# A change to a kernel

A Trainium2 kernel in raw Bass. Each change is traced through the code before it is run; then its result is given, and at the end why.

## The inputs

From the reference program:

~~~python
D_MODEL = 1024
BATCH = 1
SEQ = 256
DEPTH = 2
CHUNK = 64
Q_BLOCK = 128
EPS = 1e-6
MAX_OFFSET = 4096
HG_HEADS = 4
HG_DK = 128
HG_DV = 128
HG_WIDTH = HG_HEADS * HG_DV
MLA_HEADS = 8
MLA_NOPE = 64
MLA_ROPE = 32
MLA_V = 64
MLA_Q_LORA = 384
MLA_KV_LORA = 256
MLA_DQK = MLA_NOPE + MLA_ROPE
MLA_WIDTH = MLA_HEADS * MLA_V
ROPE_BASE = 10000.0
N_EXPERTS = 16
N_GROUPS = 4
EXPERTS_PER_GROUP = N_EXPERTS // N_GROUPS
TOPK_GROUPS = 1
TOP_K = 2
D_EXPERT = 512
IN_SIZES = (HG_HEADS * HG_DK,
            HG_HEADS * HG_DK,
            HG_HEADS * HG_DV,
            HG_WIDTH,
            MLA_Q_LORA,
            MLA_KV_LORA,
            MLA_ROPE,
            2 * D_MODEL)
IN_COLS = int(sum(IN_SIZES))
IN_SPLITS = tuple(int(v) for v in np.cumsum(IN_SIZES)[:-1])
LEFT_CHUNKS = 8
BAND_CHUNKS = LEFT_CHUNKS + 1
N_HEADS = 16
HEAD_DIM = D_MODEL // N_HEADS
REL_CLIP = 128
LRU_WIDTH = ((4 * D_MODEL // 3 + 127) // 128) * 128
N_LRU_BLOCKS = 16
LRU_C = 8.0
def setup_inputs(seed=0):
    out = dict(first_inputs(seed))
    for name, value in second_inputs(seed + 1).items():
        if name != "x":
            out[name + "_2"] = value
    return out
def setup_inputs(seed=0):
    import zlib
    import numpy as np
    out = dict(_drawn_inputs(seed))
    spreads = {}
    factors = {'norm1_g': 4.376,
     'hg_lb_logits': 4.016,
     'hg_norm_g': 3.82,
     'q_norm_g': 4.455,
     'kv_norm_g': 5.911,
     'final_g': 2.854,
     'lru_gate_a_b_2': 8.0,
     'lru_gate_x_b_2': 8.0,
     'kv_norm_g_2': 6.421,
     'kv_ada_b_2': 8.0,
     'k_norm_g_2': 8.0,
     'q_norm_g_2': 8.0,
     'rel_bias_2': 3.052}
    for name, (base, spread) in spreads.items():
        noise = np.random.default_rng([zlib.crc32(name.encode()), seed]).standard_normal(out[name].shape)
        drawn = base * np.exp(spread * noise) if base else spread * noise
        out[name] = __import__('jax').numpy.asarray(drawn.astype(out[name].dtype))
    for name, factor in factors.items():
        out[name] = (out[name] * factor).astype(out[name].dtype)
    return out
~~~

## The kernel

This version passes the check below. Parts that the changes do not touch are left out, as marked.

~~~python
from contextlib import ExitStack
import numpy as np
import concourse.bass as bass
from concourse import mybir
ALU = mybir.AluOpType
ACT = mybir.ActivationFunctionType
AX = mybir.AxisListType.X
F32 = mybir.dt.float32
F32R = mybir.dt.float32r
I32 = mybir.dt.int32
P = 128
D = 1024
T = 256
KT = D // P
TT = T // P
EPS = 1e-6
HH, DK = 4, 128
# ... lines 18 to 20 left out
NE, NG, DE = 16, 4, 512
# ... lines 22 to 28 left out
SLOTS, SLOT = 6, 4096
MIX_SLOTS = SLOTS - 1
PARTS, PART = 4, 1024
MODS = 6 * KT
AU = MODS * P // 512
EARLY = 4
LATE = AU - EARLY
# ... lines 36 to 49 left out
    at = 0
# ... lines 51 to 57 left out
NCOLS = _cols()
N1G, HGN, QNG, KVNG, N2G, LP = 0, 8, 12, 15, 17, 25
CONST = {}
def _const():
    at = 0
# ... lines 63 to 67 left out
NCONST = _const()
# ... lines 69 to 76 left out
RING = [0, 1, "ada0", "ada1", 2, "ada2", 3, "ada3", 4, "ada4", 5, "ada5", 6, "ada6", 7, "ada7", 8, "ada8", 9, 10, 11,
        "ada9", "ada10", "ada11", 12, 13, 14, 15]
AT = {u: i for i, u in enumerate(RING)}
# ... lines 80 to 83 left out
STATIC_IN = [len(range(s, len(RING), MIX_SLOTS)) for s in range(MIX_SLOTS)] + [0]
PER_LAYER = STATIC_IN
# ... lines 86 to 94 left out
        self.sem, self.names, self.n, self.given = sem, names, len(names), 0
    def one(self, name):
        assert self.names[self.given % self.n] == name, (self.names[self.given % self.n], name)
        self.given += 1
        return 1
    def at(self, name, turn=0):
        return turn * self.n + self.names.index(name) + 1
class Turns(Steps):
    def __init__(self, sem, names, first):
        super().__init__(sem, names)
        self.first = first
    def one(self, name):
        assert self.names[self.given % self.n] == name, (self.names[self.given % self.n], name)
        self.given += 1
        return 1
    def at(self, name, turn=0):
        return turn * self.n + (self.first + self.names.index(name) + 1)
FILL = ["hgate0", "hgate1", "cq0", "cq1", "ckv", "kr", "gates0", "gates1", "gates2",
        "gates3", "gates4", "gates5", "gates6", "gates7"]
W_PARTS = [(f"f{i // 2}", 0, P * i, P) for i in range(4)] + [(f"q{i // 2}", 1, P * i, P) for i in range(4)]
# ... lines 115 to 124 left out
def row(j):
# ... lines 126 to 182 left out
def transposed_act(nc, act, bank, PE, AC, l, tag, g, pT):
    act.wait_ge(PE.sem, PE.at(f"{tag}pT{g}", l))
    nc.scalar.activation(pT[:, 512 * g:512 * g + 512], bank(f"{tag}pT{g}")[:, :], ACT.Copy)\
        .then_inc(AC.sem, AC.one(f"{tag}pT{g}"))
def outputs_act(nc, act, bank, PE, AC, l, tag, o):
    for g in range(4):
        act.wait_ge(PE.sem, PE.at(f"{tag}ov{g}", l))
        for j in range(2):
            ins = nc.scalar.activation(o[VD * j:VD * j + VD, g, :],
                                       bank(f"{tag}ov{g}")[0:VD, T * j:T * j + T], ACT.Copy)
# ... lines 193 to 216 left out
def four(name):
    return [f"{name}{g}" for g in range(4)]
# ... lines 219 to 225 stand in the diff
    emptied("f0", "f1", "q0", "q1", "v0", "v1")
    fill = list(FILL)
# ... lines 228 to 234 left out
    s += six("e") + six("pT") + four("ov") + SQ2 + ["norm2", "router"] + four("rows") + SQ0 + ["next norm"]
    return s
# ... lines 237 to 243 stand in the diff
    for job in FILL[8:]:
        s += low(job)
# ... lines 246 to 263 left out
for n in range(NB):
    if n + 2 < NB and BLOCKS[n + 2][1] and pair_of(n + 2) not in PAIRS:
        PAIR_BEHIND[n] = pair_of(n + 2)
    elif n + 1 < NB and not BLOCKS[n][1] and BLOCKS[n][0] % 2 and BLOCKS[n][0] + 1 < NE:
# ... lines 268 to 296 left out
def last_mod_unit(j):
    if j < LATE + AU:
        return ("ada", 2 + (j >= LATE), KT, 0, 512 * (j + EARLY - AU * (j >= LATE)), 512)
# ... lines 300 to 341 left out
def program(nc, xT, positions, cols, consts, ext, w):
    pe1, act1, dve1 = pe_jobs(), act_steps(), dve_steps()
    with ExitStack() as ctx:
        sem = lambda name: ctx.enter_context(nc.semaphore(name))
# ... lines 346 to 348 left out
        ring = ctx.enter_context(nc.sbuf_tensor("ring", [P, SLOTS * SLOT], F32))
# ... lines 350 to 364 left out
        par = sb("par", NCOLS)
        con = sb("con", NCONST)
        posi = sb("posi", T, dt=I32)
        trig = sb("trig", 2 * T)
        lp = sb("lp", LP)
# ... lines 370 to 372 left out
        lbs = sb("lbs", 4 * HH)
        cact = sb("cact", 2 * KT)
# ... lines 375 to 381 left out
        zeros = ctx.enter_context(nc.sbuf_tensor("zeros", [P, 512], mybir.dt.bfloat16))
        lbl = sb("lbl", 2 * HH)
        wr_sb = sb("w_router", KT * NE)
# ... lines 385 to 390 left out
        ring_lo = nc.alloc_sbuf_tensor_at("ring_lo", [P, SLOTS * SLOT], F32R, offset=ring_at)
# ... lines 392 to 422 left out
        hgate = view(mix, 11264 + 16 * T, HH, T)
# ... lines 424 to 439 left out
        cond_now = view(hidden_sb, 0, KT, LATE + 31)
        cond_next = view(hidden_sb, KT * (LATE + 31), KT, EARLY + 31)
# ... lines 442 to 452 left out
        def w_hi(n):
            at = (SLOTS - 1) * SLOT + PART * (n % PARTS)
            return ring_lo[:, at:at + PART].rearrange("p (k c) -> p k c", k=KT)[:, :, 0:W_PARTS[n][3]]
        def w_unit(n, t):
            _, u, c0, width = W_PARTS[n]
            at = AT[u] % MIX_SLOTS * SLOT
            return t[:, at:at + KT * UNITS[u][3]].rearrange("p (k c) -> p k c", k=KT)[:, :, c0:c0 + width]
        def part_hi(j):
            return view(split_w, 2 * PART * (j % PARTS), KT, P)
        def part_lo(j):
            return view(split_w, 2 * PART * (j % PARTS) + PART, KT, P)
        def expert_weights(n):
            b = n % BUFFERS
            return xw if b == 2 else ring[:, 3 * SLOT * b:3 * SLOT * (b + 1)]
# ... lines 467 to 471 left out
        wr = view(wr_sb, 0, KT, NE)
        rbias = sb("router_bias", NE)[:, :]
# ... lines 474 to 476 left out
        sm = small[:, 96:640]
        nmax = [small[:, 96:120], small[:, 256:280]]
# ... lines 479 to 484 stand in the diff
        expert_full = [[sem(f"expert_{n}_{b}_full") for n in ("gate", "up", "down")] for b in range(BUFFERS)]
        cleared = sem("token_rows_cleared")
# ... lines 487 to 490 left out
        P0 = Steps(sem("prologue_pe"), ["row0", "row1", "norm", "row2", "row3", "columns"])
        A0 = Steps(sem("prologue_act"), ["c", "sq", "trig", "lb", "rows"])
        V0 = Steps(sem("prologue_dve"), ["zeros", "condition", "angles", "lb", "mods"])
        first_rows = mix[:, 4096:4608]
        rows_now = rs.rearrange("p a b -> p (a b)")
# ... lines 496 to 501 stand in the diff
        turning = [job for job in pe1 if job[1]]
        bank_of = {n: banks[i % 7] for i, (n, _) in enumerate(turning)}
        before = {n: turning[i - 7] for i, (n, _) in enumerate(turning) if i >= 7}
# ... lines 505 to 514 left out
        p2_, pT2 = [view(mix, 8192, 3072), ring[:, 3 * SLOT:3 * SLOT + 3072]], view(mix, 11264, 3072)
# ... lines 516 to 520 left out
        PR, AR, VR = Steps(sem("lru_pe_done"), [n for n, _ in R_JOBS]), Steps(sem("lru_act_done"), R_ACT), Steps(sem("lru_dve_done"), R_DVE)
        PA, AA, VA = Steps(sem("attn_pe_done"), [n for n, _ in A_JOBS]), Steps(sem("attn_act_done"), A_ACT), Steps(sem("attn_dve_done"), A_DVE)
        MLP = [(Turns(sem(f"mlp{i}_pe_done"), p, 2 * len(p)), Turns(sem(f"mlp{i}_act_done"), a, 2 * len(a)),
                Turns(sem(f"mlp{i}_dve_done"), v, 2 * len(v))) for i, (p, a, v) in enumerate(MLP_STEPS)]
# ... lines 525 to 528 left out
        y_rows = nc.dram_tensor("expert_out_rows", (CAP * (NE + XB), D), F32, kind="Internal").ap()
        R_BASE = [(i < EARLY) + 2 * PER_LAYER[i] for i in range(SLOTS)]
# ... lines 531 to 539 left out
        a_bank, a_old = banks_of(A_JOBS, 8)
        def heads(ap, n):
            return ap.unsqueeze(1).broadcast_to([ap.shape[0], n, ap.shape[1]])
# ... lines 543 to 554 stand in the diff
            def flat_slot(u, n):
# ... lines 556 to 563 stand in the diff
                        if u < EARLY:
                            sp.wait_ge(P0.sem, P0.at(f"row{u}"))
# ... lines 566 to 571 left out
                    else:
                        sp.wait_ge(PE.sem, PE.at(LAST_USE[u - MIX_SLOTS], l))
# ... lines 574 to 576 left out
                    s = u % MIX_SLOTS
                    sp.dma_start(flat_slot(s, width), unit_rows(w[name][at], height * c0, width)).then_inc(ring_full[s], 16)
                matrices = ("w_gate", "w_up", "w_down")
                def load(n, parts, which=None):
                    i, is_extra = BLOCKS[n]
                    for j in parts:
                        to = expert_weights(n)[:, SLOT * j:SLOT * j + SLOT]
                        m = w[matrices[j]][l:l + 1, bass.ds(which[0], 1) if is_extra else slice(i, i + 1)]
# ... lines 585 to 601 left out
                for n in range(BUFFERS, NB):
                    i, is_extra = BLOCKS[n]
                    which = None
                    if is_extra:
                        if i == 0:
                            sp.wait_ge(DV.sem, DV.at("rows of tokens", l))
                        e = sp.value_load(extra[0:1, i:i + 1], min_val=0, max_val=NE - 1)
# ... lines 609 to 615 left out
            for u, unit in enumerate(R_UNITS):
# ... lines 617 to 625 left out
                if len(unit) == 1:
                    sp.dma_start(slot(u, len(BAND), P), w[unit[0]].rearrange("p (n e) -> p n e", e=P))\
                        .then_inc(ring_full[s], 16)
                else:
# ... lines 630 to 632 left out
                    sp.dma_start(flat_slot(u, nk * n), unit_rows(src, at, nk * n)).then_inc(ring_full[s], 16)
            def mlp_units(layer, j, pair, waits):
                s1, s2 = MLP_SLOTS[layer][2 * pair:2 * pair + 2]
                waits(0)
                sp.dma_start(flat_slot(s1, SLOT), w["mlp_w1_2"][layer, bass.ds(j, 1)].rearrange("a p n -> p (a n)"))\
                    .then_inc(ring_full[s1], 16)
                waits(1)
                sp.dma_start(flat_slot(s2, SLOT), w["mlp_w2_2"][layer, bass.ds(j, 1)].rearrange("a p n -> p (a n)"))\
                    .then_inc(ring_full[s2], 16)
# ... lines 642 to 652 left out
            for u, unit in enumerate(A_UNITS):
# ... lines 654 to 660 left out
                if len(unit) == 1:
# ... lines 662 to 664 left out
                    src = bass.AP(rows.tensor, off, [[511, P], [P * 512, NH2], [1, n]])
                    sp.dma_start(slot(s, NH2, n), src).then_inc(ring_full[s], 16)
                else:
                    name, _, nk, _, c0, n = unit
                    sp.dma_start(flat_slot(s, nk * n), unit_rows(w[name][0], D * c0, nk * n)).then_inc(ring_full[s], 16)
# ... lines 670 to 685 left out
        def split_products(pe, out, hi, lo, x_hi, x_lo, start=False, stop=False, **kw):
            pe.matmul(out, hi, x_hi, start=start, stop=False, **kw)
            pe.matmul(out, hi, x_lo, start=False, stop=False, **kw)
            return pe.matmul(out, lo, x_hi, start=False, stop=stop, **kw)
# ... lines 690 to 703 left out
        def _(pe):
            pe.wait_ge(V0.sem, V0.at("zeros"))
            def full(u, l):
                s = AT[u] % MIX_SLOTS
                turn = AT[u] // MIX_SLOTS
                pe.wait_ge(ring_full[s], l * (16 * PER_LAYER[s]) + 16 * ((s < EARLY) + turn + 1))
            def tiles(bank, place, w_ap, c0, nk, rhs, width=P, halfway=None):
                for k in range(nk):
                    if halfway and k == nk // 2:
                        halfway()
# ... lines 714 to 720 stand in the diff
                    ins = pe.matmul(banks[7][g:g + 32, :], cond[:, k, at - j:at - j + 32], unit[:, k, :],
                                    start=(j == 0 and k < 4), stop=(j == n - 1 and k >= 4), skip_group_check=True)
# ... lines 723 to 726 left out
                return ins
            pe.wait_ge(V0.sem, V0.at("condition"))
# ... lines 729 to 734 stand in the diff
                pe.wait_ge(ring_full[u % SLOTS], 16 * (u // SLOTS + 1))
                condition_row(u, slot(u, KT, 512), EARLY, cond_now, LATE - 1).then_inc(P0.sem, P0.one(f"row{u}"))
            pe.wait_ge(A0.sem, A0.at("rows"))
            to_columns(banks[5], first_rows).then_inc(P0.sem, P0.one("columns"))
            for l in range(2):
                def job(name):
                    if name in before:
                        old, by = before[name]
                        who = AC if by == "act" else DV
                        pe.wait_ge(who.sem, who.at(old, l))
# ... lines 745 to 750 left out
                def pair_tiles(name, u, j0, rhs, nk, n=2, halfway=None):
                    b = job(name)
                    for i in range(n):
                        ins = tiles(b, i, slot(AT[u] % MIX_SLOTS, nk, UNITS[u][3]), P * (j0 + i), nk, rhs,
                                    halfway=halfway if i == 0 else None)
                    ins.then_inc(PE.sem, PE.one(name))
                def ada_row(j):
                    full(f"ada{j}", l)
                    cond, at = (cond_now, LATE - 1) if j < LATE else (cond_next, AU - 1)
# ... lines 760 to 770 stand in the diff
                        if k % 4 == 0:
                            pe.wait_ge(DV.sem, DV.at(f"h lo{k // 4}", l))
                        ins = pe.matmul(bank[:, 0:T], hi[:, k, :], hx_lo[:, k, :], start=False, stop=(k == KT - 1))
                    return ins
                def split_tiles(name):
                    b = job(name)
                    for i, n in enumerate(parts_of(name)):
# ... lines 778 to 784 stand in the diff
                                                 hx_hi[:, k, :], hx_lo[:, k, :], start=(k == 0), stop=(k == KT - 1))
                    ins.then_inc(PE.sem, PE.one(name))
                for name in ("f0", "f1", "q0", "q1"):
# ... lines 788 to 790 left out
                for n in parts_of("v1"):
                    pe.wait_ge(DV.sem, DV.at(f"lo{n}", l))
                v_hi = ring_lo[:, (SLOTS - 1) * SLOT:].rearrange("p (j k c) -> p k j c", j=PARTS, k=KT)
                at = AT[2] % MIX_SLOTS * SLOT
                v_lo = ring_lo[:, at:at + SLOT].rearrange("p (k j c) -> p k j c", k=KT, j=PARTS)
                for t in range(TT):
                    b = job(f"v{t}")
                    out = b[:, :].rearrange("p (j c) -> p j c", j=PARTS)
# ... lines 799 to 810 left out
                for i, name in enumerate(MASKED):
                    if i == 0:
                        pe.wait_ge(DV.sem, DV.at("fk", l))
                        pe.wait_ge(AC.sem, AC.at("q1", l))
# ... lines 815 to 817 left out
                    for t in range(TT):
                        b = job(f"{name} t{t}")
                        for h in range(HH):
# ... lines 821 to 826 left out
                for h in range(HH):
# ... lines 828 to 1026 left out
            def unit(u, base):
                s = A_SLOT[u] if base is A_BASE else u % SLOTS
                pe.wait_ge(ring_full[s], 16 * (base[s] + u // SLOTS + 1))
            def r_job(name):
                if name in r_old:
                    old, by = r_old[name]
                    who = AR if by == "act" else VR
                    pe.wait_ge(who.sem, who.at(old))
                return r_bank[name]
            def sum_squares(b, sq, n, A=None, names=None):
                for k in range(n):
                    if names and k % 2 == 0:
                        pe.wait_ge(A.sem, A.at(names[k // 2]))
# ... lines 1040 to 1042 left out
            pe.wait_ge(VR.sem, VR.at("h1 0"))
# ... lines 1044 to 1047 left out
            def lru_input(name, u0, i):
# ... lines 1049 to 1052 left out
                for j in range(min(2, LT - 2 * i)):
                    ins = tiles(b, j, slot(R_AT[u], KT, R_UNITS[R_AT[u]][5]), P * (2 * (i % 2) + j), KT, h_t,
                                halfway=None if u + i + j else lambda: pe.wait_ge(VR.sem, VR.at("h1 1")))
# ... lines 1056 to 1102 left out
            def mlp_pe(layer, h2):
                pe_steps, act_steps_, dve_steps_ = MLP[layer]
                pe.wait_ge(h2.sem, h2.at("h lo1"))
                pe.drain().then_inc(pe_steps.sem, pe_steps.first)
                clear_sums(pe)
                with pe.Fori(0, MLP_TURNS) as e:
                    for m in range(4):
                        pe.wait_ge(act_steps_.sem, act_steps_.at(*[("g3", e - 1), ("g1", e - 1),
                                                                   ("g2", e - 1), ("g0", e)][m]))
                        pe.wait_ge(dve_steps_.sem, dve_steps_.at(f"lo{m}", e))
                        column_part(pe, m, banks[MLP_BANK[m]][:, 0:T])\
                            .then_inc(pe_steps.sem, pe_steps.one(f"part{m}"))
                    for k in range(4):
                        pe.wait_ge(dve_steps_.sem, dve_steps_.at(f"he{k}", e))
                        pe.wait_ge(dve_steps_.sem, dve_steps_.at(f"lo{4 + k}", e))
# ... lines 1118 to 1120 left out
            def a_job(name):
                if name in a_old:
                    old, by = a_old[name]
                    who = AA if by == "act" else VA
                    pe.wait_ge(who.sem, who.at(old))
# ... lines 1126 to 1187 left out
        def _(pool):
            pool.wait_ge(PE.sem, PE.at("cross"))
            pieces = ROWS * D // (P * T)
            pool.dma_start(x_rows.rearrange("r d -> (r d)").rearrange("(p a n) -> p a n", p=P, n=T),
                           heads(as_f32(zeros[:, :]), pieces)).then_inc(cleared, 16)
            pieces = CAP * XB * D // (P * T)
            pool.dma_start(y_rows[CAP * NE:, :].rearrange("r d -> (r d)").rearrange("(p a n) -> p a n", p=P, n=T),
                           heads(as_f32(zeros[:, :]), pieces)).then_inc(cleared, 16)
            for l in range(2):
# ... lines 1197 to 1199 left out
                for i in range(4):
                    pool.indirect_dma_start(x_rows, bass.IndirectOffsetOnAxis(slots[:, i:i + 1], 0), tok[:, i % 2, :],
                                            None).then_inc(scattered, 16)
                pool.wait_ge(scattered, 64 * l + 64)
                def pair_rows(name):
                    r, i = PAIRS.index(name), int(name[2:])
                    if name.startswith("xx"):
                        at = CAP * (NE + i)
# ... lines 1208 to 1210 left out
                def store(n):
                    pool.wait_ge(MA.sem, MA.at(f"out{n}", l))
                    i, is_extra = BLOCKS[n]
                    at = CAP * (NE + i if is_extra else i)
# ... lines 1215 to 1238 left out
                for i in (0, 2, 1, 3):
                    pool.indirect_dma_start(ys[:, i, :], None, y_rows, bass.IndirectOffsetOnAxis(slots[:, i:i + 1], 0))                        .then_inc(ys_full[i % 2], 16)
# ... lines 1241 to 1246 left out
            act.drain()
            return rstd_exp(act, out)
# ... lines 1249 to 1255 stand in the diff
            act.wait_ge(V0.sem, V0.at("angles"))
            act.activation(trig[:, :], mix[:, 0:2 * T], ACT.Sin).then_inc(A0.sem, A0.one("trig"))
            act.wait_ge(V0.sem, V0.at("lb"))
            act.preload_act_table_set(LN_EXP)
            act.activation(lbs[:, 0:2 * HH], lbs[:, 0:2 * HH], ACT.Exp).then_inc(A0.sem, A0.one("lb"))
            act.wait_ge(P0.sem, P0.at("norm"))
# ... lines 1262 to 1267 stand in the diff
                    half = slice(4 * i, 4 * i + 4)
                    act.activation(h_hi[:, half, :], h_t[:, half, :], ACT.Copy).then_inc(A.sem, A.one(f"h hi{i}"))
            for l in range(2):
                def emptied(name, out, func, rows=P, width=512, **kw):
                    act.wait_ge(PE.sem, PE.at(name, l))
                    src = bank_of[name][0:rows, 0:width]
                    if len(out.shape) == 3:
# ... lines 1275 to 1294 stand in the diff
                    emptied(f"q{i}", two(qf, i), ACT.Silu)
                for i in range(2):
                    emptied(f"v{i}", vt[:, i, :], ACT.Copy)
                def fill(name):
# ... lines 1299 to 1303 left out
                    elif name == "kr":
                        act.wait_ge(PE.sem, PE.at(name, l))
# ... lines 1306 to 1312 stand in the diff
                        emptied(name, cq[:, 0:2, :], ACT.Copy)
                    else:
                        emptied(name, ckv, ACT.Copy)
# ... lines 1316 to 1318 left out
                emptied("cross", cross, ACT.Copy, scale=DK ** -0.5)
# ... lines 1320 to 1322 left out
                emptied("o0", two(oraw, 0), ACT.Copy)
                emptied("o1", two(oraw, 1), ACT.Copy)
# ... lines 1325 to 1342 left out
                for i in range(4):
                    emptied(f"q up{i}", q_a[0:DQK, 2 * i:2 * i + 2, :], ACT.Copy, rows=DQK)
                for i in range(4):
                    emptied(f"k up{i}", k_a[0:NOPE, 2 * i:2 * i + 2, :], ACT.Copy, rows=NOPE)
                for i in range(2):
                    emptied(f"v up{i}", v_a[:, i, :], ACT.Copy)
                act.wait_ge(PE.sem, PE.at(f"ada{AU - 1}", l))
                act.wait_ge(DV.sem, DV.at("cn", l))
                act.activation(rows_now, banks[7][:, :], ACT.Copy).then_inc(AC.sem, AC.one("ada rows"))
# ... lines 1352 to 1362 left out
                emptied("router", scores, ACT.Sigmoid, width=TT * NE)
                for i in range(4):
                    emptied(f"rows{i}", tok[:, i // 2, 512 * (i % 2):512 * (i % 2) + 512], ACT.Copy)
                def token_rows(name):
                    act.wait_ge(MP.sem, MP.at(name, l))
                    for j in range(2):
                        ins = act.activation((xxT if name.startswith("xx") else xpT)[:, 4 * j:4 * j + 4, :],
                                             banks[5 + j][:, :].rearrange("p (k n) -> p k n", k=4), ACT.Copy)
# ... lines 1371 to 1376 left out
                def hidden_rows(n):
                    act.wait_ge(MP.sem, MP.at(f"hT{n}", l))
                    act.activation(hTs[n % 2], banks[4][:, 0:256].rearrange("p (j n) -> p j n", j=2), ACT.Copy)\
                        .then_inc(MA.sem, MA.one(f"hT{n}"))
                def expert_out(n):
# ... lines 1382 to 1384 left out
                    act.activation(outs[n % 2], banks[2 + n % 2][:, :], ACT.Copy).then_inc(MA.sem, MA.one(f"out{n}"))
# ... lines 1386 to 1397 left out
                for t in range(TT):
                    act.wait_ge(ys_full[t], l * 32 + 32)
                    act.activation(ys[:, t, :], ys[:, t, :], ACT.Copy, scale=wts[:, t:t + 1])\
                        .then_inc(MA.sem, MA.one(f"y{t}"))
# ... lines 1402 to 1407 stand in the diff
                if len(ready) == 1:
                    act.wait_ge(V.sem, ready[0])
                    act.activation(h_t, x_t, ACT.Square).then_inc(A.sem, A.one(sq[0]))
                else:
                    for i in range(4):
                        act.wait_ge(V.sem, ready[i])
                        act.activation(h_t[:, 2 * i:2 * i + 2, :], x_t[:, 2 * i:2 * i + 2, :], ACT.Square)\
                            .then_inc(A.sem, A.one(sq[i]))
                act.wait_ge(Pj.sem, Pj.at(name))
                rstd(act, bank[name], rs[:, 0, :], D).then_inc(A.sem, A.one(name))
# ... lines 1418 to 1429 left out
            for i in range(6):
                lru_tiles("xr", i, xr[:, :, 3:T + 3], ACT.Copy)
# ... lines 1432 to 1455 left out
            act.activation(cqkv[:, 0:512], banks[7][:, :], ACT.Copy).then_inc(AR.sem, AR.one("mod rows"))
            norm_act(AR, VR, PR, r_bank, SQ2, "norm2", [VR.at(f"out{i}") for i in range(4)])
            round_stream(AR, VR)
            def mlp_act(layer, base):
                pe_steps, act_steps_, dve_steps_ = MLP[layer]
                act.drain().then_inc(act_steps_.sem, act_steps_.first)
                with act.Fori(0, MLP_TURNS // 2) as it:
                    for pair in range(2):
                        e = it * 2 + pair
                        slots = MLP_SLOTS[layer][2 * pair:2 * pair + 2]
                        def round_part(j):
                            pe_turn = e - 1 if j < 4 else e
                            act.wait_ge(pe_steps.sem, pe_steps.at(f"part{(j + 4) % 8}", pe_turn))
                            if j % 4 == 0:
                                s = slots[j // 4]
                                act.wait_ge(ring_full[s], it * 16 + 16 * (base[s] + 1))
                            act.activation(part_hi(j), mlp_raw(slots, j), ACT.Copy)\
                                .then_inc(act_steps_.sem, act_steps_.one(f"hi{j}"))
# ... lines 1474 to 1485 left out
            def taken(name, out):
# ... lines 1487 to 1490 left out
                act.activation(out, src, ACT.Copy).then_inc(AA.sem, AA.one(name))
# ... lines 1492 to 1537 left out
        def routing():
# ... lines 1539 to 1541 left out
            def cols(*shape):
# ... lines 1543 to 1609 left out
            return one, two, both, cols
        def places(one, two, both, cols, counts):
            tt, ts, stt = nc.vector.tensor_tensor, nc.vector.tensor_scalar, nc.vector.scalar_tensor_tensor
            wait = nc.vector.drain
            line = lambda: cols(1, NE).rearrange("p a e -> p (a e)")
            seen = counts[:, 0:TT * NE].rearrange("p (t e) -> p t e", t=TT)
            total = counts[:, TT * NE:(TT + 1) * NE]
# ... lines 1617 to 1623 left out
            nc.vector.tensor_tensor_scan(upto, ones[:, 0:NE], more, 0.0, ALU.mult, ALU.add)
            wait()
            tt(first, upto, more, ALU.subtract)
            passed = cols(XB, NE)
            tt(passed, upto.unsqueeze(1).broadcast_to([P, XB, NE]),
               const("extras").unsqueeze(2).broadcast_to([P, XB, NE]), ALU.is_le)
            wait()
            stt(first, first, float(CAP), const("more"), ALU.mult, ALU.add)
            which = cols(XB, 1).rearrange("p w a -> p (w a)")
            nc.vector.tensor_reduce(which, passed, AX, ALU.add)
            over = cols(TT, NE)
# ... lines 1635 to 1637 left out
            ts(extra[:, 0:XB], which, NE - 1.0, None, ALU.min)
            ts(extra[:, XB:2 * XB], which, NE - 0.5, None, ALU.is_lt)
# ... lines 1640 to 1647 left out
            at = cols(2 * TT, 1).rearrange("p w a -> p (w a)")
# ... lines 1649 to 1653 left out
        def _(dve):
# ... lines 1655 to 1657 left out
            nc.vector.memset(epsb[:, 1:2], 1.0)
            dve.drain()
# ... lines 1660 to 1666 stand in the diff
                return nc.vector.tensor_copy(cond[:, :, at:at + 1], c.unsqueeze(2))
            def columns_of(out, bank, j, n):
                src = bank[:, :].rearrange("p (m g j) -> p j m g", m=4, g=4)[:, j:j + n]
# ... lines 1670 to 1675 stand in the diff
            ts(ang, ang, const("freq"), None, ALU.mult)
            dve.drain()
# ... lines 1678 to 1695 left out
            a0, a1 = col("lb", 0, HH), col("lb", HH, HH)
            top = small[:, 0:HH]
            tt(top, a0, a1, ALU.max)
            dve.drain()
            tt(lbs[:, 0:HH], a0, top, ALU.subtract)
            tt(lbs[:, HH:2 * HH], a1, top, ALU.subtract).then_inc(V0.sem, V0.one("lb"))
            dve.wait_ge(A0.sem, A0.at("lb"))
            e0, e1, total = small[:, 4:8], small[:, 8:12], small[:, 12:16]
            tt(total, lbs[:, 0:HH], lbs[:, HH:2 * HH], ALU.add)
# ... lines 1705 to 1707 left out
            tt(e0, lbs[:, 0:HH], total, ALU.mult)
            tt(e1, lbs[:, HH:2 * HH], total, ALU.mult)
            dve.drain()
            tt(lbs[:, 0:HH], e0, e0, ALU.subtract)
            tt(total, e0, e1, ALU.add)
            dve.drain()
            tt(lbs[:, 2 * HH:3 * HH], total, e0, ALU.subtract)
            dve.drain()
# ... lines 1716 to 1722 stand in the diff
            tt(modn[:, 0:2 * KT], modn[:, 0:2 * KT], col("ada_b", 0, 2 * KT), ALU.add)
            dve.drain().then_inc(V0.sem, V0.one("mods"))
            def modulated(src, gain_scale, shift, r, V, names):
                for i, name in enumerate(names):
# ... lines 1727 to 1732 left out
                    ins.then_inc(V.sem, V.one(name))
            def stream_lo(V, A, turn=0):
                for i in range(2):
                    dve.wait_ge(A.sem, A.at(f"h hi{i}", turn))
                    half = slice(4 * i, 4 * i + 4)
                    tt(h_lo[:, half, :], h_t[:, half, :], as_f32(h_hi[:, half, :]), ALU.subtract)\
# ... lines 1739 to 1767 stand in the diff
                nc.vector.memset(bwd, 1.0)
                for h in range(HH):
                    ts(fwd[:, h, :], fwd[:, h, :], lbl[:, HH + h:HH + h + 1], lbl[:, h:h + 1], ALU.mult, ALU.add)
                dve.drain()
                ts(kf, fwd, -1.0, 1.0, ALU.mult, ALU.add).then_inc(DV.sem, DV.one("fk"))
# ... lines 1773 to 1781 left out
                def pair_sums(i, first):
                    name = MASKED[i]
                    mask = heads(const("pair")[:, P * i:P * i + P], HH)
                    for t in range(TT):
                        dve.wait_ge(PE.sem, PE.at(f"{name} t{t}", l))
                        out = pairs[t] if first else tmps[t]
                        ins = tt(out, bank(f"{name} t{t}")[:, :].rearrange("p (h n) -> p h n", h=HH),
# ... lines 1789 to 1796 left out
                rest_of("q1")
                rest_of("v1")
                dve.drain()
                dve.wait_ge(AC.sem, AC.at("q1", l))
# ... lines 1801 to 1803 left out
                for i, n in enumerate(LEVELS):
                    f, b = halves(fwd, n), halves(bwd, n)
                    nb = HH * T // (2 * n)
# ... lines 1807 to 1820 left out
                for k in range(3):
                    ts(cq[:, k, :], cq[:, k, :], lp[:, QNG + k:QNG + k + 1], None, ALU.mult)
# ... lines 1823 to 1928 left out
            condition(cond_last, WIDE - 1, cact[:, KT:2 * KT]).then_inc(VR.sem, VR.one("condition"))
# ... lines 1930 to 1982 left out
            def into_x(V, Pj, bank, g1):
                for i in range(4):
# ... lines 1985 to 1988 left out
                    ins.then_inc(V.sem, V.one(f"out{i}"))
# ... lines 1990 to 2004 left out
            def mlp_dve(layer):
                pe_steps, act_steps_, dve_steps_ = MLP[layer]
                dve.drain().then_inc(dve_steps_.sem, dve_steps_.first)
                with dve.Fori(0, MLP_TURNS // 2) as it:
                    for pair in range(2):
                        e = it * 2 + pair
                        slots = MLP_SLOTS[layer][2 * pair:2 * pair + 2]
                        def rest_of_part(j):
                            dve.wait_ge(act_steps_.sem, act_steps_.at(f"hi{j}", e))
                            tt(part_lo(j), mlp_raw(slots, j), as_f32(part_hi(j)), ALU.subtract)\
                                .then_inc(dve_steps_.sem, dve_steps_.one(f"lo{j}"))
# ... lines 2016 to 2045 left out
            for u, ap in ((6, bias_a[0:64, :, 64:P]), (7, bias_b[0:64, :, T - 64:T])):
                dve.wait_ge(ring_full[A_SLOT[u]], 16 * (A_BASE[A_SLOT[u]] + 2))
# ... lines 2048 to 2074 left out
def shape_constants():
    con = np.zeros((P, NCONST), np.float32)
# ... lines 2077 to 2112 left out
def kernel(**inputs):
# ... lines 2114 to 2116 left out
    cols = np.zeros((P, NCOLS), np.float32)
# ... lines 2118 to 2174 left out
~~~

## The check

Each version is built for the chip and then run in the instruction-level simulator with its race detector on. The run must end, and the outputs must be finite and agree with the reference within bounds. A version can fail by a data race, a semaphore race, a deadlock, NaN or inf, wrong values, a read of memory that it has not written, or a refusal by the build. The simulator fills memory that was never written with NaN and refuses most reads of bytes that still belong to an earlier tile.

## Change 1, to the kernel above

~~~diff
--- before.py
+++ after.py
@@ -219,7 +219,7 @@
 def value_jobs(tag=""):
     return [(n, "act") for n in six(f"{tag}pT") + four(f"{tag}ov")]
 def act_steps():
-    s = ["h hi0", "h hi1", "hi0", "hi1", "hi2", "hi3"]
+    s = ["h hi0", "h hi1", "hi2", "hi3"]
     def emptied(*jobs):
         for j in jobs:
             s.extend([j] + [f"hi{n}" for n in parts_behind(j)])
@@ -237,7 +237,7 @@
 def low(job):
     return [f"lo{n}" for n in parts_of(job)]
 def dve_steps():
-    s = ["h1 0", "h1 1", "lo0", "h lo0", "h lo1", "lo1"] + low("f1") + low("q0") + ["fk"] + low("q1") + low("v1")
+    s = ["h1 0", "h1 1", "h lo0", "h lo1"] + low("f1") + low("q0") + ["fk"] + low("q1") + low("v1")
     s += ["qk L1"] + low(FILL[0]) + ["diag t0", "diag t1"]
     for i, n in enumerate(LEVELS):
         s += [f"qk L{2 * n}"] + low(FILL[i + 1]) + [f"L{n} t0", f"L{n} t1"]
@@ -479,6 +479,7 @@
         sums = [small[:, 120:144], small[:, 280:304]]
         def as_f32(ap):
             return ap.bitcast(F32)
+        cols_loaded = sem("columns_loaded")
         loaded = sem("inputs_loaded")
         x_loaded = sem("x_loaded")
         ring_full = [sem(f"ring_full{i}") for i in range(SLOTS)]
@@ -496,6 +497,8 @@
         PE = Steps(sem("pe_done"), [n for n, _ in pe1] + ["next norm"])
         AC = Turns(sem("act_done"), act1, 1)
         DV = Steps(sem("dve_done"), dve1)
+        FH = Turns(sem("first_parts_rounded"), ["hi0", "hi1"], 0)
+        FL = Turns(sem("first_parts_rest_done"), ["lo0", "lo1"], 0)
         MA = Turns(sem("moe_act_done"), MOE_ACT, 0)
         MP = Turns(sem("moe_pe_done"), MOE_PE, 0)
         MV = Turns(sem("moe_dve_done"), MOE_DVE, 0)
@@ -543,12 +546,7 @@
         block = ctx.enter_context(nc.Block())
         @block.sync
         def _(sp):
-            sp.dma_start(par[:, :], cols).then_inc(loaded, 16)
-            sp.dma_start(con[:, :], consts).then_inc(loaded, 16)
-            sp.dma_start(wr, w["w_router"].rearrange("(k p) n -> p k n", p=P)).then_inc(loaded, 16)
-            sp.dma_start(rbias, w["router_bias"].rearrange("(a n) -> a n", a=1).to_broadcast([P, NE]))\
-                .then_inc(loaded, 16)
-            sp.dma_start(posi[:, :], positions.to_broadcast([P, T])).then_inc(loaded, 16)
+            sp.dma_start(par[:, :], cols).then_inc(cols_loaded, 16)
             ada = w["ada"]
             def unit_rows(m, at, n):
                 return m[at:at + P * n].rearrange("(p n) -> p n", p=P)
@@ -556,8 +554,13 @@
                 return ring[:, (u % SLOTS) * SLOT:(u % SLOTS) * SLOT + n]
             for u in range(EARLY):
                 sp.dma_start(flat_slot(u, SLOT), unit_rows(ada[0], D * 512 * u, SLOT)).then_inc(ring_full[u % SLOTS], 16)
-                if u == 0:
+                if u == 1:
                     sp.dma_start(x_t, xT).then_inc(x_loaded, 16)
+                    sp.dma_start(con[:, :], consts).then_inc(loaded, 16)
+            sp.dma_start(posi[:, :], positions.to_broadcast([P, T])).then_inc(loaded, 16)
+            sp.dma_start(wr, w["w_router"].rearrange("(k p) n -> p k n", p=P)).then_inc(loaded, 16)
+            sp.dma_start(rbias, w["router_bias"].rearrange("(a n) -> a n", a=1).to_broadcast([P, NE]))\
+                .then_inc(loaded, 16)
             for l in range(2):
                 for u, (name, height, c0, n) in enumerate(RING_UNITS):
                     if u < MIX_SLOTS:
@@ -714,7 +717,6 @@
                     ins = pe.matmul(bank[0:width, place * T:place * T + T], w_ap[:, k, c0:c0 + width],
                                     rhs[:, k, :], start=(k == 0), stop=(k == nk - 1))
                 return ins
-            pe.wait_ge(loaded, 16 * 5)
             def condition_row(j, unit, n, cond, at):
                 for k in range(KT):
                     g = 32 * (k % 4)
@@ -729,6 +731,7 @@
             for u in range(EARLY):
                 if u == 2:
                     pe.wait_ge(A0.sem, A0.at("sq"))
+                    pe.wait_ge(loaded, 16 * 4)
                     for k in range(KT):
                         ins = pe.matmul(banks[6][:, 0:T], ones, h_t[:, k, :], start=(k == 0), stop=(k == KT - 1))
                     ins.then_inc(P0.sem, P0.one("norm"))
@@ -760,11 +763,12 @@
                     condition_row(j, slot(AT[f"ada{j}"] % MIX_SLOTS, KT, 512), AU, cond, at).then_inc(PE.sem, PE.one(f"ada{j}"))
                 def first_tile(bank):
                     hi, lo = w_hi(0), w_unit(0, ring_lo)
-                    pe.wait_ge(AC.sem, AC.at("hi0", l))
-                    pe.wait_ge(AC.sem, AC.at("h hi1", l))
+                    pe.wait_ge(FH.sem, FH.at("hi0", l))
                     for k in range(KT):
+                        if k % 4 == 0:
+                            pe.wait_ge(AC.sem, AC.at(f"h hi{k // 4}", l))
                         pe.matmul(bank[:, 0:T], hi[:, k, :], hx_hi[:, k, :], start=(k == 0), stop=False)
-                    pe.wait_ge(DV.sem, DV.at("lo0", l))
+                    pe.wait_ge(FL.sem, FL.at("lo0", l))
                     for k in range(KT):
                         pe.matmul(bank[:, 0:T], lo[:, k, :], hx_hi[:, k, :], start=False, stop=False)
                     for k in range(KT):
@@ -778,7 +782,8 @@
                         if n == 0:
                             first_tile(b)
                             continue
-                        pe.wait_ge(DV.sem, DV.at(f"lo{n}", l))
+                        who = FL if n < 2 else DV
+                        pe.wait_ge(who.sem, who.at(f"lo{n}", l))
                         hi, lo = w_hi(n), w_unit(n, ring_lo)
                         for k in range(KT):
                             ins = split_products(pe, b[0:W_PARTS[n][3], T * i:T * i + T], hi[:, k, :], lo[:, k, :],
@@ -1249,7 +1254,7 @@
         @block.scalar
         def _(act):
             act.wait_ge(V0.sem, V0.at("zeros"))
-            act.wait_ge(loaded, 16 * 5)
+            act.wait_ge(cols_loaded, 16)
             act.activation(cact[:, :], col("c", 0, 2 * KT), ACT.Silu).then_inc(A0.sem, A0.one("c"))
             act.wait_ge(x_loaded, 16)
             act.activation(h_t, x_t, ACT.Square).then_inc(A0.sem, A0.one("sq"))
@@ -1262,6 +1267,15 @@
             rstd(act, banks[6], rs[:, 0, :], D).then_inc(AC.sem, AC.first)
             act.wait_ge(P0.sem, P0.at(f"row{EARLY - 1}"))
             act.activation(first_rows, banks[7][:, :], ACT.Copy).then_inc(A0.sem, A0.one("rows"))
+            def round_part(n, l, A=AC):
+                u = W_PARTS[n][1]
+                s = AT[u] % MIX_SLOTS
+                act.wait_ge(ring_full[s], l * (16 * PER_LAYER[s]) + 16 * ((s < EARLY) + AT[u] // MIX_SLOTS + 1))
+                act.activation(w_hi(n), w_unit(n, ring), ACT.Copy).then_inc(A.sem, A.one(f"hi{n}"))
+            def first_parts(l):
+                for n in range(2):
+                    round_part(n, l, FH)
+            first_parts(0)
             def round_stream(A, V, turn=0):
                 for i in range(2):
                     act.wait_ge(V.sem, V.at(H2[i], turn))
@@ -1275,20 +1289,15 @@
                         src = src.rearrange("p (a b) -> p a b", a=out.shape[1])
                     act.activation(out, src, func, **kw).then_inc(AC.sem, AC.one(name))
                     for n in parts_behind(name):
-                        round_part(n)
-                def round_part(n):
-                    u = W_PARTS[n][1]
-                    s = AT[u] % MIX_SLOTS
-                    act.wait_ge(ring_full[s], l * (16 * PER_LAYER[s]) + 16 * ((s < EARLY) + AT[u] // MIX_SLOTS + 1))
-                    act.activation(w_hi(n), w_unit(n, ring), ACT.Copy).then_inc(AC.sem, AC.one(f"hi{n}"))
+                        round_part(n, l)
                 def two(t, i, n=2):
                     return t[:, 2 * i:2 * i + n, :]
                 for i in range(2):
                     act.wait_ge(DV.sem, DV.at(f"h1 {i}", l))
                     half = slice(4 * i, 4 * i + 4)
                     act.activation(hx_hi[:, half, :], h_t[:, half, :], ACT.Copy).then_inc(AC.sem, AC.one(f"h hi{i}"))
-                for n in range(PARTS):
-                    round_part(n)
+                for n in range(2, PARTS):
+                    round_part(n, l)
                 for i in range(2):
                     emptied(f"f{i}", two(fwd, i), ACT.Sigmoid)
                 for i in range(2):
@@ -1306,7 +1315,7 @@
                         act.activation(krs[NOPE:DQK, :], bank_of[name][0:ROPE, 0:T], ACT.Copy)\
                             .then_inc(AC.sem, AC.one(name))
                         for n in parts_behind(name):
-                            round_part(n)
+                            round_part(n, l)
                     elif name == "cq1":
                         emptied(name, cq[:, 2:3, :], ACT.Copy, width=T)
                     elif name == "cq0":
@@ -1402,6 +1411,8 @@
                 for i in range(4):
                     act.wait_ge(DV.sem, DV.at(X2[i], l))
                     act.activation(two(h_t, i), two(x_t, i), ACT.Square).then_inc(AC.sem, AC.one(SQ0[i]))
+                if l == 0:
+                    first_parts(1)
                 act.wait_ge(PE.sem, PE.at("next norm", l))
                 rstd(act, banks[7], rs[:, 0, :], D).then_inc(AC.sem, AC.one("next norm"))
             def norm_act(A, V, Pj, bank, sq, name, ready):
@@ -1660,7 +1671,7 @@
             for i in range(NE):
                 nc.vector.memset(order[:, i:i + 1], float(NE - i))
             dve.drain().then_inc(V0.sem, V0.one("zeros"))
-            dve.wait_ge(loaded, 16 * 5)
+            dve.wait_ge(cols_loaded, 16)
             def condition(cond, at, c):
                 nc.vector.memset(cond, 0.0)
                 dve.drain()
@@ -1670,6 +1681,7 @@
                 nc.vector.tensor_reduce(out.rearrange("p (j m) -> p j m", m=4), src, AX, ALU.add)
             dve.wait_ge(A0.sem, A0.at("c"))
             condition(cond_now, LATE - 1, cact[:, 0:KT]).then_inc(V0.sem, V0.one("condition"))
+            dve.wait_ge(loaded, 16 * 4)
             ang, n = mix[:, 2 * T:3 * T], mix[:, 3 * T:4 * T]
             nc.vector.tensor_copy(ang, posi[:, :])
             dve.drain()
@@ -1716,7 +1728,23 @@
             for i in range(2):
                 ts(lbs[:, (2 * i + 1) * HH:(2 * i + 2) * HH], lbs[:, 2 * i * HH:(2 * i + 1) * HH], -1.0, 1.0,
                    ALU.mult, ALU.add)
+            def prepare(l):
+                dve.drain()
+                nc.vector.tensor_copy(lp[:, :], par[:, l * LP:l * LP + LP])
+                nc.vector.tensor_copy(lbl[:, :], lbs[:, l * (2 * HH):(l + 1) * (2 * HH)])
+                condition(cond_now, LATE - 1, cact[:, 0:KT])
+                condition(cond_next, AU - 1, cact[:, l * KT:(l + 1) * KT])
+            def rest_of_part(n, l, V=DV):
+                who = FH if n < 2 else AC
+                dve.wait_ge(who.sem, who.at(f"hi{n}", l))
+                tt(w_unit(n, ring_lo), w_unit(n, ring), as_f32(w_hi(n)), ALU.subtract).then_inc(V.sem, V.one(f"lo{n}"))
+            def first_rests(l):
+                for n in range(2):
+                    rest_of_part(n, l, FL)
             dve.wait_ge(x_loaded, 16)
+            dve.wait_ge(P0.sem, P0.at(f"row{EARLY - 1}"))
+            prepare(0)
+            first_rests(0)
             dve.wait_ge(P0.sem, P0.at("columns"))
             columns_of(modn[:, 0:2 * KT], banks[5], 0, EARLY)
             dve.drain()
@@ -1739,29 +1767,24 @@
                         .then_inc(V.sem, V.one(f"h lo{i}"))
             for l in range(2):
                 bank = lambda name: bank_of[name]
-                nc.vector.tensor_copy(lp[:, :], par[:, bass.ds(l * LP, LP)])
-                nc.vector.tensor_copy(lbl[:, :], lbs[:, bass.ds(l * (2 * HH), 2 * HH)])
+                if l:
+                    prepare(l)
                 nc.vector.tensor_copy(mod[:, 0:2 * KT], modn[:, 0:2 * KT])
-                condition(cond_now, LATE - 1, cact[:, 0:KT])
-                condition(cond_next, AU - 1, cact[:, bass.ds(l * KT, KT)])
+                dve.drain()
                 stt(amod[:, 0:KT], mod[:, KT:2 * KT], 1.0, lp[:, N1G:N1G + KT], ALU.add, ALU.mult)
                 dve.drain()
+                if l:
+                    first_rests(l)
                 dve.wait_ge(AC.sem, AC.at("next norm", l - 1))
                 modulated(x_t, amod[:, 0:KT], mod[:, 0:KT], rs[:, 0, :], DV, ["h1 0", "h1 1"])
-                def rest_of_part(n):
-                    dve.wait_ge(AC.sem, AC.at(f"hi{n}", l))
-                    tt(w_unit(n, ring_lo), w_unit(n, ring), as_f32(w_hi(n)), ALU.subtract)\
-                        .then_inc(DV.sem, DV.one(f"lo{n}"))
                 def rest_of(job):
                     for n in parts_of(job):
-                        rest_of_part(n)
-                rest_of_part(0)
+                        rest_of_part(n, l)
                 for i in range(2):
                     dve.wait_ge(AC.sem, AC.at(f"h hi{i}", l))
                     half = slice(4 * i, 4 * i + 4)
                     tt(hx_lo[:, half, :], h_t[:, half, :], as_f32(hx_hi[:, half, :]), ALU.subtract)\
                         .then_inc(DV.sem, DV.one(f"h lo{i}"))
-                rest_of_part(1)
                 rest_of("f1")
                 rest_of("q0")
                 dve.wait_ge(AC.sem, AC.at("f1", l))
~~~

### Trace

1. Hunks in order.
 - `act_steps`: hi0 and hi1 leave AC's list.
 - `dve_steps`: lo0 and lo1 leave DV's list.
 - New semaphore `cols_loaded`; new counters `FH` (hi0, hi1) and `FL` (lo0, lo1).
 - SP: `par` signals `cols_loaded`; `con`, `posi`, `wr`, `rbias` are reordered on `loaded`; `x_t` moves behind unit 1.
 - PE: the `loaded` wait moves to u == 2 with 16*4; `first_tile` waits on FH, FL and the h hi halves; part 1 waits on FL.
 - ACT: `cols_loaded` wait; `round_part` is hoisted with argument l; `first_parts(0)` follows "rows", `first_parts(1)` follows SQ0 of layer 0.
 - DVE: `cols_loaded` and then `loaded`; `prepare` (lp, lbl, cond_now, cond_next) and `first_rests` (ring slot 0) run earlier; a drain follows the mod copy.

2. Step lists against code. ACT's AC order is now h hi0, h hi1, then `range(2, PARTS)` gives hi2, hi3, then f0. The list is the same. DVE's order is h1 0, h1 1, h lo0, h lo1, then `rest_of("f1")`. W_PARTS gives f1 parts 2 and 3, so lo2, lo3, which equals `low("f1")`. The `one` asserts hold. AC has first = 1, and `AC.at("next norm", -1)` is -n + 1 + (n-1) + 1 = 1, met by `.then_inc(AC.sem, AC.first)` whatever n is.

3. FH and FL values. first = 0 and n = 2, so at(hi0,0) = 1, at(hi1,0) = 2, at(hi0,1) = 3, at(hi1,1) = 4. ACT alone increments FH and DVE alone FL, in that order; each is incremented four times. No other incrementer can meet those waits. Parts 0 and 1 both belong to f0, so the `who = FL if n < 2` branch covers exactly the moved ones.

4. `loaded` count. `con`, `posi`, `wr`, `rbias` make 4 x 16 = 64, and both remaining waits are 16*4, the full total, so intermediate increments of DMAs in flight cannot satisfy them. `par` is alone on `cols_loaded`. A `loaded` wait of 80 in an unprinted line would hang; the three printed waits are all converted.

5. What reads constants early? PE rows 0 and 1 read `cond_now` (behind V0 "condition") and ring slots 0 and 1 (behind ring_full 16). `ones` and the transposing constants are first read at u == 2 or later, after the 64. ACT reads `col("c")` from par, behind `cols_loaded`; `x_t` is behind `x_loaded`. ACT's later constant use follows V0 "angles", which follows DVE's 64. DVE reads `posi` and `const("freq")` after its own 64. Closed by `dve.wait_ge(loaded, 16 * 4)` before `ang`.

6. Prologue cycle? SP queues par, ada0, ada1, x, con, ada2, ada3, posi, wr, rbias without waiting, then waits on P0 row0. PE gives row0 from ring_full[0] = 16. norm needs sq and 64, both from transfers already issued. ACT's `first_parts(0)` needs ring_full[0] >= 16*(1+0+1) = 32, the load of unit 0 after row0. ACT has issued "rows" before blocking, so PE "columns" is free. DVE waits on P0 row3 = 5, then FH. No cycle.

7. Prologue memory for part 0. w_hi(0) and w_hi(1) are at 5*4096 + 0 and + 1024, slot 5. Early loads use slots 0 to 3 and the mix ring has 5 slots, so nothing else is there in layer 0's start. DVE writes `w_unit(n, ring_lo)` in slot 0 after FH hi{n}; ACT's read of part 1 concerns columns 128 to 255 and DVE's write of part 0 columns 0 to 127 within each k, so they are disjoint. The F32R operands are still produced by the same ACT and DVE instructions.

8. Could `prepare(0)` overwrite something PE still reads? `cond_now` is the operand of row0 to row3; `dve.wait_ge(P0.sem, P0.at(f"row{EARLY - 1}"))` precedes `prepare(0)`. AU is 12 and LATE is 8, so cond_now spans 312 columns and cond_next starts at 312: disjoint. PE's next read is an ada row after f0, which waits for FL lo0, a later instruction of DVE. `lbs` is written by `ts` just before and `prepare` opens with `dve.drain()`, which the same-engine read needs. `par` offsets equal the old `bass.ds` ones. The copies to `lp` and `lbl` are followed by drains (inside `condition`, then after mod) before `stt` reads lp.

9. mod. In layer 0 `modn` is finished by `dve.drain().then_inc(V0.sem, ...)`; then copy, drain, `stt` reading `mod`. The new drain closes that read. In layer 1 `prepare(1)` stands where the old copies stood, with a drain added, so its relation to `hidden_sb` readers is not loosened.

10. Layer 1, slot 5. `first_parts(1)` writes w_hi there before `h1`. Previous content: `expert_weights` with b = 1 takes slots 3 to 5, so down weights lie in slot 5. Can PE still be reading them? ACT comes after `expert_out` for the blocks, whose evacuation of `banks[2 + n % 2]` needs PE's output of that block, and after MA "y", which needs `ys_full`, gathered after the stores that wait on `MA.at(f"out{n}")`. PE's matmuls complete in order, per the Trainium skill's TensorE page, so an output seen implies earlier reads are done. The expert DMA into slot 5 was awaited before those matmuls. Layer 1's ring loads use only slots 0 to 4. Closed.

11. Layer 1 wait value. Slot 0 has PER_LAYER = len(range(0,28,5)) = 6. The wait is 96 + 16*2 = 128 = 8 loads: one early, six in layer 0, one in layer 1. It cannot be met by the seven earlier ones (112). Correct data.

12. Does ACT's earlier block on ring_full[0] close a cycle? ACT now needs layer 1's unit 0 before giving "next norm". PE's "next norm" needs only SQ0, already issued. DVE runs `prepare(1)`, then waits on FH. SP's layer 1 wait for u < MIX_SLOTS is left out; only if it rests on AC "next norm" or a later step is there a hang. Slot 0's data needs only expert reads finished, all behind ACT at this point. The printed lines show no such wait.

13. `first_tile`. k = 0 waits h hi0, k = 4 waits h hi1; `hx_hi[:, k, :]` for k < 4 is the first half. The second loop over hx_hi comes after both. FL lo0 covers the in-place rest. The first write into f0's bank now precedes h hi1, but it still follows h hi0, which follows DVE's h1 0. DVE's later step h1 1 works on `x_t` and `h_t`, not PSUM.

14. Reuse of w_hi(0) and w_hi(1) by parts 4 and 5. ACT rounds them behind emptied jobs, so after PE's f0, which waited for FL lo0 and lo1; thus DVE's reads of old hi are done. Names: the inner `round_part(j)` of `mlp_act` is local to it, and printed calls all pass l. Unprinted callers cannot be checked.

15. Weighing. Counts, step orders and both reuse regions close. The riskiest new access is ACT's write of slot 5 at the end of layer 0, closed by ACT's prior waits for PE's expert outputs. What remains open is SP's unprinted wait for layer 1's unit 0 and any unprinted caller of the re-signed helpers. The forecast is that the version passes.

Verdict before the run: it passes the check (chance of passing: 84 in 100).

### Result

The version passed the check.

## Why change 1 passed

A near version failed with a data race:

~~~text
RaceCondition: Single-core race (core 0)
READ(lbs) without proper synchronization with prior op WRITE(lbs) which is DVE instruction #49, but this READ is only synchronized with DVE instructions through #48.
Prior Instruction I-9772 : DVE TensorScalarPtr out=[dt.float32@lbs_set+4:[[16, 128], [1, 4]]] in=[dt.float32@lbs_set:[[16, 128], [1, 4]], -1, 1] op0=AluOpType.mult reverse0=False op1=AluOpType.add reverse1=False apply_transpose=False is_tensor_scalar_addr=False is_scalar_tensor_tensor=False is_tensor_tensor_scan=False negate_second_output=False 
Current Instruction I-9777 : DVE TensorCopy out=[dt.float32@lbl_set:[[8, 128], [1, 8]]] in=[dt.float32@lbs_set:[[16, 128], [1, 8]]] 
~~~

From that version to this one:

~~~diff
--- before.py
+++ after.py
@@ -1730,4 +1730,5 @@
                    ALU.mult, ALU.add)
             def prepare(l):
+                dve.drain()
                 nc.vector.tensor_copy(lp[:, :], par[:, l * LP:l * LP + LP])
                 nc.vector.tensor_copy(lbl[:, :], lbs[:, l * (2 * HH):(l + 1) * (2 * HH)])
~~~

The easiest place to break was `prepare(0)`. The last `lbs` writes are the loop `ts(lbs[:, (2 * i + 1) * HH:...]`, and the change now calls `prepare(0)` soon after them. Its second copy reads `lbs[:, l * (2 * HH):(l + 1) * (2 * HH)]` into `lbl`.

The near version lacked the opening `dve.drain()`. Its message names writer I-9772, with output `lbs_set+4`, 4 elements per partition. That is the trip i = 0. Reader I-9777 takes 8 elements from `lbs_set`, which include those four. The read was synchronized only through DVE #48, while the write is #49. The waits in between, on `x_loaded` and P0 `row3`, order DVE behind other agents, not behind its own write.

In the kernel before the change the `lbl` copy stood behind the `columns_of` work, a `dve.drain()` and `dve.drain().then_inc(V0.sem, V0.one("mods"))`. Moving the copy ahead of those drains removed that protection, and the new drain restores it.

The deciding rule is the message's: a same-engine read needs synchronization past the write. The Trainium skill's VectorE page says the same of a read-after-write, though it also measured that one intervening DVE op removes the stale read. The second `ts` and the `lp` copy stand between here, so harm on a chip is unclear; not run.

The trace in hindsight. The forecast was right. Step 8 decided it: it found `lbs` "written by `ts` just before" and closed the read with the opening `dve.drain()`, exactly the line the near version lacks. Step 15 ranked ACT's slot 5 write as the riskiest access, but the near run failed at `lbs`.



The pass settles in the simulator the doubts left open: an unprinted `loaded` wait of 80 (step 4), SP's wait before layer 1's unit 0 (step 12) and unprinted callers of the helpers (step 14). Step 8's place for PE's next `cond_now` read, step 10's chain through the stores and gathers, and step 14's use of `parts_behind` also rested on left-out lines.

To carry over. When a block of DVE copies is moved earlier, list every drain that stood between each copied buffer's last DVE write and the old place, and check that one still stands before the new place; waits like those on `x_loaded` and P0 `row3` here do not order DVE behind its own write.
